# A change to a kernel

A Trainium2 kernel in Tile. Each change is traced through the code before it is run; then its result is given, and at the end why.

## The inputs

From the reference program:

~~~python
D_MODEL = 1024
BATCH = 1
SEQ = 1024
DEPTH = 1
CHUNK = 64
Q_BLOCK = 128
HEAD_DIM = 64
MIX_WIDTH = D_MODEL
A_WIDTH = MIX_WIDTH // 2
B_WIDTH = MIX_WIDTH - A_WIDTH
A_HEADS = A_WIDTH // HEAD_DIM
B_HEADS = B_WIDTH // HEAD_DIM
KV_LATENT = 128
IDX_HEADS = 4
IDX_DIM = 32
TOPK_MAX = 256
NUM_BUCKETS = 32
MAX_DISTANCE = 128
ROPE_BASE = 10000.0
RMS_EPS = 1e-6
GN_EPS = 1e-5
FFN_HIDDEN = ((-(-(8 * D_MODEL) // 3) + 255) // 256) * 256
IN_SIZES = [A_WIDTH, KV_LATENT, IDX_HEADS * IDX_DIM, IDX_DIM, IDX_HEADS,
            B_WIDTH, B_WIDTH, B_WIDTH, B_WIDTH]
IN_WIDTH = sum(IN_SIZES)
IN_OFFSETS = [int(o) for o in np.cumsum(IN_SIZES)[:-1]]
kernel_name = "hybrid_dsa_retention_chunk_causal"
_drawn_inputs = setup_inputs
def setup_inputs(seed: int = 0) -> dict:
    key = jax.random.key(seed)
    ks = jax.random.split(key, 20)
    f32 = jnp.float32
    def nrm(k, shape, fan_in):
        return jax.random.normal(k, shape, f32) * fan_in ** -0.5
    def gain(k, shape):
        return 1.0 + 0.02 * jax.random.normal(k, shape, f32)
    return {
        "x": jax.random.normal(ks[0], (BATCH, SEQ, D_MODEL), f32),
        "norm1_w": gain(ks[1], (DEPTH, D_MODEL)),
        "w_in": nrm(ks[2], (DEPTH, D_MODEL, IN_WIDTH), D_MODEL),
        "q_norm_w": gain(ks[3], (DEPTH, HEAD_DIM)),
        "k_norm_w": gain(ks[4], (DEPTH, HEAD_DIM)),
        "kv_norm_w": gain(ks[5], (DEPTH, KV_LATENT)),
        "w_uk": nrm(ks[6], (DEPTH, KV_LATENT, HEAD_DIM), KV_LATENT),
        "w_uv": nrm(ks[7], (DEPTH, KV_LATENT, HEAD_DIM), KV_LATENT),
        "rel_bias": 0.1 * jax.random.normal(ks[8], (NUM_BUCKETS, A_HEADS), f32),
        "ret_gn_w": gain(ks[9], (DEPTH, B_WIDTH)),
        "ret_gn_b": 0.02 * jax.random.normal(ks[10], (DEPTH, B_WIDTH), f32),
        "w_out": nrm(ks[11], (DEPTH, MIX_WIDTH, D_MODEL), MIX_WIDTH),
        "norm2_w": gain(ks[12], (DEPTH, D_MODEL)),
        "w_gate": nrm(ks[13], (DEPTH, D_MODEL, FFN_HIDDEN), D_MODEL),
        "w_up": nrm(ks[14], (DEPTH, D_MODEL, FFN_HIDDEN), D_MODEL),
        "w_down": nrm(ks[15], (DEPTH, FFN_HIDDEN, D_MODEL), FFN_HIDDEN),
    }
def setup_inputs(seed=0):
    import zlib
    import numpy as np
    out = dict(_drawn_inputs(seed))
    spreads = {}
    factors = {'q_norm_w': 8.0,
     'k_norm_w': 8.0,
     'kv_norm_w': 8.0,
     'rel_bias': 8.0,
     'ret_gn_w': 31.586,
     'ret_gn_b': 29.857,
     'norm2_w': 13.065}
    for name, (base, spread) in spreads.items():
        noise = np.random.default_rng([zlib.crc32(name.encode()), seed]).standard_normal(out[name].shape)
        drawn = base * np.exp(spread * noise) if base else spread * noise
        out[name] = __import__('jax').numpy.asarray(drawn.astype(out[name].dtype))
    for name, factor in factors.items():
        out[name] = (out[name] * factor).astype(out[name].dtype)
    return out
~~~

## The kernel

This version passes the check below. Parts that the changes do not touch are left out, as marked.

~~~python
import numpy as np
import concourse.bass as bass
import concourse.tile as tile
from concourse import mybir
F32 = mybir.dt.float32
F32R = mybir.dt.float32r
BF16 = mybir.dt.bfloat16
U32 = mybir.dt.uint32
AF = mybir.ActivationFunctionType
OP = mybir.AluOpType
AX = mybir.AxisListType
PSUM = bass.MemoryType.PSUM
S, D = 1024, 1024
NB = 8
KT = 8
H = 8
DH = 64
TOPK = 256
FFN = 2816
NH = FFN // 128
RMS_EPS = 1e-6
GN_EPS = 1e-5
C_Q, C_C, C_QB, C_KB, C_VB, C_GB = 0, 512, 804, 1316, 1828, 2340
NEG = -1.0e30
BIG = 3.0e38
SUB = 2
# ... lines 27 to 46 left out
    bits = np.tile((np.uint32(1) << np.arange(32, dtype=np.uint32))[None, :], (128, 1))
    eye = np.eye(128, dtype=f)
# ... lines 49 to 65 left out
def extent(v):
    lo = v.offset % v.ap[0][0] if v.ap[0][0] else 0
# ... lines 68 to 81 left out
class Thread:
    def __init__(self, limit, lanes, gate):
        self.limit, self.lanes, self.gate, self.queue, self.active = limit, lanes, gate, [], []
    def fill(self):
        while self.queue and len(self.active) < self.lanes:
            self.active.append(self.queue.pop(0))
        return self.active
class Layer:
    def __init__(self, tc, a, out, stack):
        self.tc, self.nc, self.a, self.out = tc, Engines(self, tc.nc), a, out
        self.clock = {"tensor": 0.0}
        self.busy = {"vector": [], "scalar": [], "gpsimd": []}
        self.issued_at, self.at, self.floor, self.issued = 0.0, 0.0, 0.0, 0
        self.written, self.touched, self.rings = {}, {}, {}
        self.x = a["x"][0]
        self.w_in, self.w_out = a["w_in"][0], a["w_out"][0]
# ... lines 98 to 103 stand in the diff
        ring.append(t[:].tensor.name)
        if len(ring) > bufs:
            self.written[ring[-1]] = [(0, 1 << 30, self.touched.get(ring[-1 - bufs], 0.0), "")]
        return t
    def pd(self, n=512):
        return self.new(self.ps, [128, 512], F32, "d", self.nd)[:, :n]
    def pt(self, n=512):
# ... lines 111 to 122 stand in the diff
        return self.new(self.per, [128, n], dt, tag, bufs)
    def first_loads(self):
        nc, a = self.nc, self.a
        self.half = self.sb([128, 16], tag="half")
        nc.vector.memset(self.half, -0.5)
        nc.scalar.activation(self.small(2, "ss2")[:, 0:1], self.half[:, 0:1], AF.Square)
        self.x_load(0, (nc.sync, nc.sync))
        self.n1 = self.sb([128, KT], tag="n1")
        nc.sync.dma_start(self.n1, a["n1"])
        warm = self.junk()
        nc.vector.memset(warm, 0.0)
        p = self.pd()
        for _ in range(WARM):
            nc.tensor.matmul(p, warm[:, :128], warm[:, :512], start=True, stop=True)
        self.x_load(1, (nc.scalar, nc.scalar))
# ... lines 138 to 147 left out
        self.eye = self.sb([128, 128], tag="eye")
# ... lines 149 to 163 left out
    def constants2(self):
        nc, a = self.nc, self.a
        self.cos = self.st([128, NB, 32], tag="cos")
        self.sin = self.st([128, NB, 32], tag="sin")
        nc.scalar.dma_start(self.cos, a["cos"])
        nc.scalar.dma_start(self.sin, a["sin"])
        self.causal = self.st([128, 128], tag="causal")
        nc.scalar.dma_start(self.causal, a["causal"])
        self.gnw = self.st([128, 512], tag="gnw")
        self.gnb = self.st([128, 512], tag="gnb")
        nc.scalar.dma_start(self.gnw, a["ret_gn_w"].to_broadcast([128, 512]))
        nc.scalar.dma_start(self.gnb, a["ret_gn_b"].to_broadcast([128, 512]))
# ... lines 176 to 190 stand in the diff
            nc.vector.tensor_tensor(bias[:, h:h + 4], bias[:, h:h + 4], far[:, h:h + 4, None].to_broadcast([128, 4, 256]),
                                    op=OP.subtract)
            if h == 4:
                nc.vector.memset(bias[0:64, :, 192:256], NEG)
                self.bias = bias
            yield
    def rsqrt(self, out, ssum, eps, more=None):
        nc = self.nc
        w = ssum.shape[1]
        t = self.small(16, "rq")[:, :w]
        if more is None:
            nc.vector.tensor_scalar(t, ssum, eps, None, op0=OP.add)
        else:
            nc.vector.tensor_scalar(t, ssum, more, eps, op0=OP.add, op1=OP.add)
        nc.gpsimd.tensor_tensor(out, t, self.half[:, :w], op=OP.pow)
    def wpair(self):
        return (self.sb([128, 2336], F32R, tag="whi", bufs=2), self.sb([128, 2336], F32R, tag="wlo", bufs=2))
    def chunk(self, parts, n):
        step = 4 if n <= 256 else 2
# ... lines 210 to 214 left out
    def pieces(self, loads, step, n, rows):
        nc = self.nc
        first, self.warm = not self.warm, True
        hi, lo = self.wpair()
        hi = hi[:, :rows * n].rearrange("p (k n) -> p k n", n=n)
        lo = lo[:, :rows * n].rearrange("p (k n) -> p k n", n=n)
        def fill():
            late = None
            for i, parts in enumerate(loads):
                if late:
# ... lines 225 to 231 stand in the diff
                    o += w
                ks = slice(i * step, i * step + step)
                sub = step // SUB if step % SUB == 0 else step
                for k0 in range(0, step, sub):
                    ks = slice(i * step + k0, i * step + k0 + sub)
                    if late:
                        late()
                    if first and i == 0:
                        nc.vector.tensor_copy(hi[:, ks, :], raw[:, k0:k0 + sub, :])
                    else:
                        nc.scalar.activation(hi[:, ks, :], raw[:, k0:k0 + sub, :], AF.Copy)
                    late = lambda ks=ks, raw=raw, k0=k0: nc.vector.tensor_tensor(
                        lo[:, ks, :], raw[:, k0:k0 + sub, :], hi[:, ks, :].bitcast(F32), op=OP.subtract)
# ... lines 245 to 250 stand in the diff
        hi = self.Thi[:, ks, slot, :]
        self.nc.scalar.activation(hi, v, AF.Copy)
        self.nc.vector.tensor_tensor(self.Tlo[:, ks, slot, :], v, hi.bitcast(F32), op=OP.subtract)
    def transpose_in(self, src, slot, g, scale=None):
        nc = self.nc
        p = self.pt()
# ... lines 257 to 262 left out
    def scale_in(self, p, slot, g, scale):
        nc = self.nc
        for k in range(4):
            kk = 4 * g + k
            nc.scalar.activation(self.Thi[:, kk, slot, :], p[:, k * 128:k * 128 + 128], AF.Identity,
                                 scale=scale[:, kk:kk + 1])
        for k in range(4):
            kk = 4 * g + k
            nc.vector.scalar_tensor_tensor(self.Tlo[:, kk, slot, :], p[:, k * 128:k * 128 + 128],
# ... lines 272 to 278 stand in the diff
            self.at = self.clock["tensor"] + 4.0
            self.go("root", self.x_weigh(b))
    def x_weigh(self, b):
        for g in range(2):
            x = self.xr[b][g].rearrange("p (k n) -> p k n", n=128)
            self.nc.vector.tensor_tensor(x, x, self.n1[:, 4 * g:4 * g + 4, None].to_broadcast([128, 4, 128]), op=OP.mult)
# ... lines 285 to 287 left out
    def x_block(self, b):
        nc = self.nc
        self.until(lambda: b < 4 or b in self.weighed, "root")
        for g in range(2):
            if b < 4:
                self.scale_in(self.xr[b][g], b, g, self.n1)
            else:
                self.split_in(self.xr[b][g], b % 4, g)
        if 4 <= b < NB - 2:
            self.x_load(b + 2, (nc.scalar, nc.scalar))
    def x_stats(self, b):
        nc = self.nc
        x = [self.ma[2 * (b % 2) + s] for s in range(2)]
        for s in range(2):
            nc.sync.dma_start(x[s], self.x[b * 128:(b + 1) * 128, 512 * s:512 * s + 512])
        yield
        ss = self.small(2, "ss2")
        for s in range(2):
            nc.scalar.activation(self.waste(512), x[s], AF.Square, scale=D ** -0.5, accum_out=ss[:, s:s + 1])
        self.rsqrt(self.rstd[:, b:b + 1], ss[:, 0:1], RMS_EPS, ss[:, 1:2])
        self.rooted.add(b)
        yield
        nc.vector.tensor_scalar(self.rsh[:, b:b + 1], self.rstd[:, b:b + 1], 0.5, None, op0=OP.mult)
        nc.vector.tensor_scalar(self.sqk[:, b, :], self.sqk[:, b, :], self.rstd[:, b:b + 1], None, op0=OP.mult)
        self.scaled.add(b)
        yield
    def stats(self, b):
        job = self.x_stats(b)
        self.at = self.clock["tensor"]
        next(job)
        self.go("root", job)
    def token_major(self, p, slot, w):
        nc = self.nc
        hi, lo = w
        for k in range(KT):
# ... lines 323 to 325 left out
            self.tick()
    def post_idx(self, b, p):
        nc = self.nc
        self.until(lambda: b in self.rooted and self.keyed >= b - 2, "root", "key")
        self.until(lambda: b < 6 or b - 4 in self.scored, "key", "sel")
        ci = self.st([128, 292], tag="ci", bufs=2)
# ... lines 332 to 338 stand in the diff
        nc = self.nc
        ss = self.small(2, "ssc")
        rc = self.small(2, "rc")
        nc.scalar.activation(self.waste(128), ci[:, :128], AF.Square, accum_out=ss[:, 0:1])
        self.rsqrt(rc[:, 0:1], ss[:, 0:1], 128 * RMS_EPS)
        pc = self.pt(128)
        nc.tensor.transpose(pc, ci[:, 0:128], self.eye)
        ct = self.st([128, 128], tag="ct", bufs=2)
        nc.scalar.activation(ct, pc, AF.Identity, scale=self.kvw)
# ... lines 348 to 351 left out
        nc.scalar.activation(kv, pk, AF.Identity, scale=rc[:, 0:1])
# ... lines 353 to 370 left out
        nc.scalar.activation(self.ikT[:, c], ptr[:, 128:256], AF.Copy)
        nc.vector.tensor_tensor(self.ikT[64:128, c], ptr[64:128, 128:256], self.ikT[64:128, c].bitcast(F32),
                                op=OP.subtract)
        self.keyed = b
        yield
    def post_q(self, b, c, p):
# ... lines 377 to 383 stand in the diff
        nc.scalar.activation(sq, q, AF.Square)
        ss = self.small(4, "ssq")
        nc.vector.tensor_reduce(ss, sq.rearrange("p (h d) -> p h d", d=DH), axis=AX.X, op=OP.add)
        self.rsqrt(self.rq[:, b, 4 * c:4 * c + 4], ss, DH * RMS_EPS)
        self.qready.add((b, c))
    def post_qk(self, b, pr, p):
# ... lines 390 to 392 left out
        for u in range(4):
            col = (0 if u < 2 else 8) + 2 * pr + (u % 2)
            nc.scalar.activation(z[:, u * 64:u * 64 + 64], p[:, u * 64:u * 64 + 64], AF.Identity,
                                 scale=self.sqk[:, b, col:col + 1])
        z4 = z.rearrange("p (u s d) -> p u s d", s=2, d=32)
        t = self.st([128, 256], tag="t1", bufs=2)
        t4 = t.rearrange("p (u s d) -> p u s d", s=2, d=32)
# ... lines 400 to 418 left out
        nc.scalar.activation(sg, p, AF.Tanh, scale=self.rsh[:, b:b + 1])
# ... lines 420 to 422 left out
        while (b, c) not in self.normed:
# ... lines 424 to 428 left out
    def retention(self, i, b, pr, r, v):
# ... lines 430 to 447 left out
        py = self.pt(256)
        st = self.state[:, pr, :]
# ... lines 450 to 462 left out
            self.mb[b] = self.mtile("mb", b)
# ... lines 464 to 485 left out
        nc.vector.tensor_tensor(yf, yf, self.gnw[:, c], op=OP.mult)
        nc.vector.tensor_tensor(yf, yf, self.gnb[:, c], op=OP.add)
        self.normed.add((b, pr // 2))
        yield
    def scores(self, b):
        nc = self.nc
# ... lines 492 to 498 stand in the diff
        self.scored.add(b)
# ... lines 500 to 520 stand in the diff
                    nc.vector.tensor_scalar(s, rl, self.iw[:, b, 0:1], 0.0, op0=OP.mult, op1=OP.add)
                else:
                    nc.vector.scalar_tensor_tensor(s, rl, self.iw[:, b, h:h + 1], s, op0=OP.mult, op1=OP.add)
                yield
        nc.vector.memset(sc[0:64, n - 64:n], -BIG)
    def topk(self, bs):
# ... lines 527 to 535 left out
        for i, b in enumerate(bs):
            junk = self.junk()
            n = (b + 1) * 128
            nc.vector.tensor_scalar(junk[:, :n], self.sc[b], 0.0, 0.0, op0=OP.is_ge, op1=OP.add,
                                    accum_out=cnt[:, i:i + 1])
# ... lines 541 to 546 left out
        for bit in range(30, -1, -1):
            for i, b in enumerate(bs):
                nc.scalar.activation(self.junk()[:, :(b + 1) * 128], self.sc[b], AF.Sign, bias=cd[:, i:i + 1].bitcast(F32),
                                     accum_out=cnt[:, i:i + 1])
# ... lines 551 to 563 left out
        for i, b in enumerate(bs):
            nc.vector.tensor_scalar(self.junk()[:, :(b + 1) * 128], self.sc[b], t[:, i:i + 1], 0.0, op0=OP.is_gt, op1=OP.add,
                                    accum_out=cnt[:, i:i + 1])
# ... lines 567 to 569 left out
        for i, b in enumerate(bs):
# ... lines 571 to 583 left out
            nc.vector.tensor_scalar(self.sc[b], c, -NEG, NEG, op0=OP.mult, op1=OP.add)
            yield
    def attention(self, b):
        nc = self.nc
        n = (b + 1) * 128
        near = min(n, 256)
# ... lines 590 to 596 stand in the diff
        nc.vector.tensor_tensor(qd.rearrange("p (h d) -> p h d", d=DH), self.q[b].rearrange("p (h d) -> p h d", d=DH),
                                self.rq[:, b, :, None].to_broadcast([128, H, DH]), op=OP.mult)
        yield
        p = self.pt()
        for hp in range(H // 2):
            nc.tensor.transpose(p[:, hp * 128:hp * 128 + 128], qd[:, hp * 128:hp * 128 + 128], self.eye)
        pv = p.rearrange("p (h n) -> p h n", n=128)
        dst = qT.rearrange("p (h s n) -> p h s n", s=2, n=128)
        half = [slice(64 * s, 64 * s + 64) for s in range(2)]
        for s in range(2):
            nc.scalar.activation(dst[half[s], :, s, :], pv[half[s]], AF.Identity, scale=self.qw[half[s]])
        for s in range(2):
            nc.vector.scalar_tensor_tensor(dst[half[1 - s], :, s, :], pv[half[s]], self.qw[half[s]],
                                           dst[half[s], :, s, :].bitcast(F32), op0=OP.mult, op1=OP.subtract)
        yield
        self.qused.add(b)
        nm = self.small(16, "nm", bufs=2)
        sums = self.small(8, "sums", bufs=2)
        last = None
# ... lines 616 to 622 stand in the diff
            for s in range(2):
                h = 2 * hp + s
                pl = self.new(self.ps, [128, self.lmax], F32, "l", 1)[:, :n]
                for c0 in range(0, n, 512):
                    w = min(512, n - c0)
                    for i, kk in enumerate((self.kkhi, self.kklo)):
# ... lines 629 to 645 left out
            todo = None
            for j0 in range(0, b + 1, 2):
                nj = min(2, b + 1 - j0)
                p = self.pt(nj * 256)
                for j in range(nj):
# ... lines 651 to 658 stand in the diff
                    self.pv(b, pa, *todo)
                todo = (j0, nj, ph, plo)
                self.busyL = j0 + nj <= b
                yield
            self.pv(b, pa, *todo)
# ... lines 664 to 670 stand in the diff
        p = self.pt()
        for hp in range(H // 2):
            nc.tensor.transpose(p[:, hp * 128:hp * 128 + 128], wide[:, hp * 128:hp * 128 + 128], self.eye)
        nc.vector.tensor_tensor(self.ma[b], self.ma[b], p, op=OP.mult)
        yield
        self.done.add(b)
# ... lines 677 to 683 stand in the diff
            c = slice(128 * hp, 128 * hp + 128)
            nc.vector.tensor_tensor(self.ma[b][low, c], pa[low, 0:128], t[low], op=OP.add)
            nc.vector.tensor_tensor(self.ma[b][high, c], pa[high, 128:256], t[high], op=OP.add)
        return add
    def pv(self, b, pa, j0, nj, ph, plo):
# ... lines 689 to 692 left out
    def select(self, bs):
        for b in bs:
            while b >= 4 and b - 2 not in self.done:
                yield
            yield from self.scores(b)
        yield from self.topk(bs)
        self.selected.update(bs)
    def charge(self, name, op, args, kw):
# ... lines 701 to 709 left out
        elif name in ("scalar", "sync"):
# ... lines 711 to 718 left out
        for v in aps:
            lo, hi = extent(v)
# ... lines 721 to 731 left out
        self.at = max(self.at, end)
# ... lines 733 to 754 left out
    def go(self, name, gen):
        self.threads[name].queue.append([gen, self.at])
    def step(self, th, job):
        n = self.issued
        back, self.at = self.at, job[1]
# ... lines 760 to 763 left out
    def tick(self):
        for th in self.threads.values():
            more = True
            while more:
                more = False
                for job in list(th.fill()):
                    now = self.clock["tensor"]
                    if job[1] + th.gate <= now and self.backlog() <= th.limit and self.step(th, job):
                        more = True
# ... lines 773 to 777 left out
    def drain(self, *names):
        idle = lambda: not any(self.threads[n].queue or self.threads[n].active for n in names)
        self.until(idle, *(names if names == ("w",) else self.threads))
    def evacuate(self):
        self.at = self.clock["tensor"]
    def plan(self):
        gu = lambda j: lambda: self.chunk([(self.w_gate, 128 * j, 128), (self.w_up, 128 * j, 128)], 256)
        col = lambda parts, n: lambda: self.chunk(parts, n)
        row = lambda r, g, c: lambda: self.chunk_rows(self.w_down, 128 * r, g, 512 * c)
        for half in range(2):
            for kind, parts, n in self.in_plan(half):
                yield col(parts, n)
        for half in range(2):
# ... lines 791 to 798 stand in the diff
        if self.wnext is None:
            self.wnext, fill = next(self.wplan)()
            self.go("w", fill)
        self.drain("w")
        w = self.wnext
        f = next(self.wplan, None)
        if f:
            self.wnext, fill = f()
            self.at = self.clock["tensor"]
            self.go("w", fill)
        return w
    def in_plan(self, half):
        kinds = {"q": C_Q, "v": C_VB, "g": C_GB}
        plan = [("idx", [(self.w_in, C_C, 292)], 292)]
        for kind, i in PLAN[half]:
            if kind == "qk":
                parts = [(self.w_in, C_QB + 128 * i, 128), (self.w_in, C_KB + 128 * i, 128)]
            else:
                parts = [(self.w_in, kinds[kind] + 256 * i, 256)]
            plan.append(((kind, i), parts, 256))
        return plan
    def in_proj(self, half, hook, start):
        bs = [4 * half + i for i in range(4)]
        plan = self.in_plan(half)
        for i, (kind, _, n) in enumerate(plan):
# ... lines 824 to 852 left out
                    self.post_g(b, kind[1], p)
            if i in start:
                start[i]()
    def out_prep(self, b):
# ... lines 857 to 868 stand in the diff
            for b in bs:
                p = self.pd(256)
                self.token_major(p, b % 4, w)
                xs = self.x1[b][c // 2][:, 256 * (c % 2):256 * (c % 2) + 256]
# ... lines 873 to 880 stand in the diff
        nc = self.nc
        x1 = self.x1[b]
        ss = self.small(2, "ss2")
        rs = self.small(1, "rs2", bufs=2)
        for s in range(2):
            nc.scalar.activation(self.waste(512), x1[s], AF.Square, accum_out=ss[:, s:s + 1])
        self.rsqrt(rs, ss[:, 0:1], D * RMS_EPS, ss[:, 1:2])
        xn = self.sb([128, 1024], tag="wraw", bufs=3)
# ... lines 889 to 894 stand in the diff
            hh = self.st([128, 4, 512], F32R, tag="hh", bufs=1)
            hl = self.st([128, 4, 512], F32R, tag="hl", bufs=1)
            for j in range(g):
                hi, lo = self.weights()
                ps = [self.pd(), self.pd()]
# ... lines 900 to 911 left out
                th = self.st([128, 512], tag="th")
                nc.scalar.activation(th, ps[0], AF.Tanh, scale=0.5)
                nc.vector.scalar_tensor_tensor(th, th, 1.0, ps[0], op0=OP.add, op1=OP.mult)
                nc.vector.tensor_tensor(th, th, ps[1], op=OP.mult)
                nc.scalar.activation(hh[:, j, :], th, AF.Copy, scale=0.5)
# ... lines 917 to 941 stand in the diff
        self.Tlo = self.sb([128, KT, 4, 128], F32R, tag="Tlo")
        self.rstd = self.sb([128, NB], tag="rstd")
# ... lines 944 to 953 stand in the diff
        self.groups = [(0, 4), (4, 4), (8, 4), (12, 4), (16, 4), (20, 2)]
        self.made = self.kept = self.gates = self.gated = 0
        self.normed, self.qready, self.qused, self.scored = set(), set(), set(), set()
# ... lines 957 to 1004 stand in the diff
def build(tc, a, out):
    from contextlib import ExitStack
    with ExitStack() as stack:
        Layer(tc, a, out, stack).run()
# ... lines 1009 to 1024 left out
~~~

## The check

Each version is built for the chip and then run in the instruction-level simulator with its race detector on. The run must end, and the outputs must be finite and agree with the reference within bounds. A version can fail by a data race, a semaphore race, a deadlock, NaN or inf, wrong values, a read of memory that it has not written, or a refusal by the build. The simulator fills memory that was never written with NaN and refuses most reads of bytes that still belong to an earlier tile. Tile gives a tile its slot at its first write; tiles of one tag take their slots in the order in which the code first writes them, while other ready work may be reordered; a deadlock over slots is found when the kernel is built.

## Change 1, to the kernel above

~~~diff
--- before.py
+++ after.py
@@ -98,6 +98,7 @@
         self.w_gate, self.w_up, self.w_down = a["w_gate"][0], a["w_up"][0], a["w_down"][0]
         pool = lambda n, **k: stack.enter_context(tc.tile_pool(name=n, **k))
         self.per = pool("per", bufs=1)
+        self.early = None
     def new(self, pool, shape, dt, tag, bufs):
         t = pool.tile(shape, dt, tag=tag, name=tag, bufs=bufs)
         ring = self.rings.setdefault(tag, [])
@@ -111,12 +112,14 @@
         return self.new(self.ps, [128, 512], F32, "t", self.nt)[:, :n]
     def sb(self, shape, dt=F32, tag=None, bufs=1):
         return self.new(self.per, shape, dt, tag, bufs)
+    def at_(self, shape, dt=F32, tag=None, bufs=1):
+        return self.new(self.early, shape, dt, tag, bufs)
     def st(self, shape, dt=F32, tag=None, bufs=1):
         return self.new(self.stage, shape, dt, tag, bufs)
     def L(self, n):
         return self.st([128, self.lmax], tag="L", bufs=2)[:, :n]
     def junk(self):
-        return self.sb([128, 1024], BF16, tag="junk")
+        return self.at_([128, 1024], BF16, tag="junk")
     def waste(self, n):
         return self.sb([128, 512], BF16, tag="waste")[:, :n]
     def small(self, n, tag, dt=F32, bufs=4):
@@ -176,15 +179,15 @@
         self.n2 = self.sb([128, KT], tag="n2")
         nc.scalar.dma_start(self.n2, a["norm2_w"].rearrange("o (k p) -> p (o k)", p=128))
         nc.vector.tensor_scalar(self.n2, self.n2, D ** 0.5, None, op0=OP.mult)
-        self.bits = self.sb([128, 32], U32, tag="bits")
+        self.bits = self.at_([128, 32], U32, tag="bits")
         nc.scalar.dma_start(self.bits, a["bits"])
         self.big = self.sb([128, 1], tag="big")
         nc.vector.memset(self.big, BIG)
     def bias_tables(self):
         nc, a = self.nc, self.a
-        far = self.sb([128, 8], tag="far")
+        far = self.at_([128, 8], tag="far")
         nc.scalar.dma_start(far, a["rel_bias"][15:16, :].to_broadcast([128, 8]))
-        bias = self.sb([128, H, 256], tag="bias")
+        bias = self.at_([128, H, 256], tag="bias")
         nc.scalar.dma_start(bias, a["near"])
         yield
         for h in (0, 4):
@@ -225,7 +228,7 @@
                     late()
                     late = None
                 tag, bufs = ("sc", 2) if first and i == 3 else ("wraw", 3)
-                raw = self.sb([128, 1024], tag=tag, bufs=bufs)[:, :step * n].rearrange("p (k n) -> p k n", n=n)
+                raw = (self.at_ if tag == "sc" else self.sb)([128, 1024], tag=tag, bufs=bufs)[:, :step * n].rearrange("p (k n) -> p k n", n=n)
                 o = 0
                 for src, w in parts:
                     nc.sync.dma_start(raw[:, :, o:o + w], src.rearrange("(k p) n -> p k n", p=128))
@@ -245,6 +248,54 @@
                     yield
             late()
         return (hi, lo), fill()
+    def quad(self, pr, n):
+        got = self.quads.setdefault(pr, [])
+        while len(got) < n and pr < NH // 2:
+            r, c = divmod(len(got), 2)
+            q = self.st([128, 2, 4, 128], tag="quad", bufs=6)
+            for u, w in enumerate((self.w_gate, self.w_up)):
+                self.nc.sync.dma_start(q[:, u], w[512 * c:512 * c + 512, 256 * pr + 128 * r:256 * pr + 128 * r + 128]
+                                       .rearrange("(k p) n -> p k n", p=128))
+            got.append(q)
+        return got
+    def factor(self, pr, m):
+        nc = self.nc
+        q = self.quad(pr, 4)
+        if m == 0:
+            self.quad(pr + 1, 2)
+        new = lambda: self.st([128, 2, 4, 128], tag="S", bufs=2)
+        add = lambda out, a, b, op: nc.vector.tensor_tensor(out, a, b, op=op)
+        if m == 2:
+            self.s1, self.s2 = new(), new()
+            add(self.s1, q[2], q[3], OP.add)
+            add(self.s2, self.s1, q[0], OP.subtract)
+            return self.s2
+        if m == 3:
+            return self.s1
+        if m == 4:
+            s3 = new()
+            add(s3, q[0], q[2], OP.subtract)
+            return s3
+        if m == 5:
+            add(self.s2, q[1], self.s2, OP.subtract)
+            return self.s2
+        return q[{0: 0, 1: 1, 6: 3}[m]]
+    def chunk_parts(self, items):
+        nc = self.nc
+        hi, lo = [t[:, :1024 * len(items)].rearrange("p (i u k n) -> p i u k n", u=2, k=4, n=128) for t in self.wpair()]
+        def fill():
+            late = None
+            for i, (pr, m) in enumerate(items):
+                if late:
+                    late()
+                src = self.factor(pr, m)
+                nc.scalar.activation(hi[:, i], src, AF.Copy)
+                late = lambda i=i, src=src: nc.vector.tensor_tensor(lo[:, i], src, hi[:, i].bitcast(F32), op=OP.subtract)
+                if m in (5, 6):
+                    self.quad(pr + 1, m - 2)
+                yield
+            late()
+        return (hi, lo), fill()
     def split_in(self, src, slot, g):
         v = src.rearrange("p (k n) -> p k n", n=128)
         ks = slice(4 * g, 4 * g + 4)
@@ -272,7 +323,7 @@
                                            scale[:, kk:kk + 1], self.Thi[:, kk, slot, :].bitcast(F32),
                                            op0=OP.mult, op1=OP.subtract)
     def x_load(self, b, queues):
-        xr = self.xr[b] = [self.sb([128, 512], tag="mb_", bufs=8) for _ in range(2)]
+        xr = self.xr[b] = [self.at_([128, 512], tag="mb_", bufs=8) for _ in range(2)]
         for s in range(2):
             queues[s].dma_start(xr[s], self.a["xt"][b, :, 512 * s:512 * s + 512])
         if b >= 4:
@@ -332,7 +383,7 @@
         nc.scalar.activation(ci, p, AF.Identity, scale=self.rstd[:, b:b + 1])
         nc.vector.tensor_scalar(self.iw[:, b, :], ci[:, 288:292], 0.5, None, op0=OP.mult)
         if b >= 2:
-            self.iq[b] = self.sb([128, 128], tag="iq", bufs=4)
+            self.iq[b] = self.at_([128, 128], tag="iq", bufs=4)
             nc.vector.tensor_copy(self.iq[b], ci[:, 128:256])
         self.go("key", self.keys(b, ci))
     def keys(self, b, ci):
@@ -377,7 +428,7 @@
         nc = self.nc
         if c == 0:
             self.until(lambda: b < 4 or b - 4 in self.qused, *self.threads)
-            self.q[b] = self.sb([128, 512], tag="q", bufs=4)
+            self.q[b] = self.at_([128, 512], tag="q", bufs=4)
         q = self.q[b][:, c * 256:(c + 1) * 256]
         nc.scalar.activation(q, p, AF.Identity, scale=self.rstd[:, b:b + 1])
         sq = self.st([128, 256], tag="t1", bufs=2)
@@ -492,7 +543,7 @@
         n = (b + 1) * 128
         while self.keyed < b:
             yield
-        dup = self.sb([128, 512], tag="rl", bufs=2)
+        dup = self.at_([128, 512], tag="rl", bufs=2)
         nc.vector.tensor_copy(dup.rearrange("p (h r d) -> p h r d", r=4, d=32),
                               self.iq[b].rearrange("p (h d) -> p h d", d=32)[:, :, None, :].to_broadcast([128, 4, 4, 32]))
         yield
@@ -500,21 +551,21 @@
         pq = self.pt()
         for h in range(4):
             nc.tensor.transpose(pq[:, h * 128:h * 128 + 128], dup[:, h * 128:h * 128 + 128], self.eye)
-        iqT = self.sb([128, 512], F32R, tag="iqT", bufs=1)
+        iqT = self.at_([128, 512], F32R, tag="iqT", bufs=1)
         nc.scalar.activation(iqT, pq, AF.Copy)
         for r0 in (32, 96):
             r = slice(r0, r0 + 32)
             nc.vector.tensor_tensor(iqT[r], pq[r], iqT[r].bitcast(F32), op=OP.subtract)
         yield
         yield
-        sc = self.sb([128, 1024], tag="sc", bufs=2)[:, :n]
+        sc = self.at_([128, 1024], tag="sc", bufs=2)[:, :n]
         self.sc[b] = sc
         for c0 in range(0, n, 512):
             w = min(512, n - c0)
             for h in range(4):
                 p = self.pt(w)
                 nc.tensor.matmul(p, iqT[:, h * 128:h * 128 + 128], self.ikT[:, c0:c0 + w], start=True, stop=True)
-                rl = self.sb([128, 512], tag="rl", bufs=2)[:, :w]
+                rl = self.at_([128, 512], tag="rl", bufs=2)[:, :w]
                 nc.scalar.activation(rl, p, AF.Relu, scale=32 ** -0.5)
                 s = sc[:, c0:c0 + w]
                 if h == 0:
@@ -590,7 +641,7 @@
         far = n - near
         while self.bias is None or b >= 2 and b not in self.selected:
             yield
-        qT = self.sb([128, 1024], F32R, tag="qT", bufs=1)
+        qT = self.at_([128, 1024], F32R, tag="qT", bufs=1)
         while not {(b, 0), (b, 1)} <= self.qready:
             yield
         qd = self.L(512)
@@ -616,7 +667,7 @@
         for hp in range(H // 2):
             bias = self.bias[:, 2 * hp:2 * hp + 2, 256 - near:]
             if b >= 2:
-                mb = self.sb([128, 2, 256], tag="mb")
+                mb = self.at_([128, 2, 256], tag="mb")
                 nc.vector.tensor_tensor(mb, bias, self.sc[b][:, None, far:n].to_broadcast([128, 2, near]), op=OP.add)
                 bias = mb
             Ls = []
@@ -651,8 +702,8 @@
                     for s in range(2):
                         nc.tensor.transpose(p[:, (2 * j + s) * 128:(2 * j + s + 1) * 128],
                                             Ls[s][:, (j0 + j) * 128:(j0 + j + 1) * 128], self.eye)
-                ph = self.sb([128, 512], F32R, tag="ph", bufs=2)[:, :nj * 256]
-                plo = self.sb([128, 512], F32R, tag="plo", bufs=2)[:, :nj * 256]
+                ph = self.at_([128, 512], F32R, tag="ph", bufs=2)[:, :nj * 256]
+                plo = self.at_([128, 512], F32R, tag="plo", bufs=2)[:, :nj * 256]
                 nc.scalar.activation(ph, p, AF.Copy)
                 nc.vector.tensor_tensor(plo, p, ph.bitcast(F32), op=OP.subtract)
                 if todo:
@@ -664,7 +715,7 @@
             last = self.heads_out(b, hp, pa)
         rec = self.small(8, "rec", bufs=2)
         nc.vector.reciprocal(rec, sums)
-        wide = self.sb([128, 512], tag="rl", bufs=2)
+        wide = self.at_([128, 512], tag="rl", bufs=2)
         nc.scalar.activation(wide.rearrange("p (h d) -> p h d", d=DH), rec[:, :, None].to_broadcast([128, H, DH]), AF.Copy)
         yield
         last()
@@ -677,7 +728,7 @@
     def heads_out(self, b, hp, pa):
         nc = self.nc
         low, high = slice(0, 64), slice(64, 128)
-        t = self.sb([128, 128], tag="oT")
+        t = self.at_([128, 128], tag="oT")
         nc.scalar.activation(t[low], pa[high, 0:128], AF.Copy)
         nc.scalar.activation(t[high], pa[low, 128:256], AF.Copy)
         def add():
@@ -791,8 +842,13 @@
             for c in range(4):
                 yield col([(self.w_out, 256 * c, 256)], 256)
             for j0, g in self.groups:
-                for j in range(g):
-                    yield gu(j0 + j)
+                if half == 0:
+                    for j in range(g):
+                        yield gu(j0 + j)
+                else:
+                    parts = [(j0 // 2 + i, m) for i in range(g // 2) for m in range(7)]
+                    for i in range(0, len(parts), 2):
+                        yield lambda i=i, parts=parts: self.chunk_parts(parts[i:i + 2])
                 for c in range(2):
                     yield row(j0, g, c)
     def weights(self):
@@ -857,12 +913,12 @@
         nc = self.nc
         self.split_in(self.ma[b], b % 4, 0)
         self.transpose_in(self.mb[b], b % 4, 1)
-        self.x1[b] = [self.mtile("ma", b), self.mtile("mb", b)]
-        for s in range(2):
-            nc.sync.dma_start(self.x1[b][s], self.x[b * 128:(b + 1) * 128, 512 * s:512 * s + 512])
-    def out_proj(self, half):
-        nc = self.nc
-        bs = [4 * half + i for i in range(4)]
+    def x1_load(self, b, tiles):
+        self.x1[b] = tiles
+        for s in range(2):
+            self.nc.sync.dma_start(self.x1[b][s], self.x[b * 128:(b + 1) * 128, 512 * s:512 * s + 512])
+    def out_proj(self, bs, norm):
+        nc = self.nc
         late = []
         for c in range(4):
             w = self.weights()
@@ -873,8 +929,8 @@
                 self.evacuate()
                 nc.vector.tensor_tensor(xs, p, xs, op=OP.add)
                 if c == 3:
-                    late.append(self.norm2(b))
-                    if b % 4 in (1, 2, 3):
+                    late.append(norm(b))
+                    if len(late) > 1:
                         late.pop(0)()
         return late
     def norm2(self, b):
@@ -889,6 +945,117 @@
         for s in range(2):
             nc.vector.tensor_scalar(xn[:, 512 * s:512 * s + 512], x1[s], rs, None, op0=OP.mult)
         return lambda: [self.transpose_in(xn[:, 512 * g:512 * g + 512], b % 4, g, self.n2) for g in range(2)]
+    def norm2s(self, b):
+        nc = self.nc
+        x1 = self.x1[b]
+        ss = self.small(2, "ss2")
+        rs = self.small(1, "rs2", bufs=2)
+        for s in range(2):
+            nc.scalar.activation(self.waste(512), x1[s], AF.Square, scale=D ** -0.5, accum_out=ss[:, s:s + 1])
+        self.rsqrt(rs, ss[:, 0:1], RMS_EPS, ss[:, 1:2])
+        xn = self.sb([128, 1024], tag="wraw", bufs=3)
+        for s in range(2):
+            c = slice(512 * s, 512 * s + 512)
+            nc.vector.scalar_tensor_tensor(xn[:, c], x1[s], rs, self.n2row[:, c], op0=OP.mult, op1=OP.mult)
+        return lambda: self.turned(b, xn)
+    def split_part(self, m, t, src):
+        c = slice(128 * t, 128 * t + 128)
+        self.nc.scalar.activation(self.Phi[:, m, :, c], src, AF.Copy)
+        self.nc.vector.tensor_tensor(self.Plo[:, m, :, c], src, self.Phi[:, m, :, c].bitcast(F32), op=OP.subtract)
+    def turned(self, b, xn):
+        nc = self.nc
+        x = self.st([128, 8, 128], tag="cc", bufs=2)
+        for g in range(2):
+            p = self.pt()
+            for k in range(4):
+                nc.tensor.transpose(p[:, k * 128:k * 128 + 128], xn[:, 512 * g + k * 128:512 * g + k * 128 + 128], self.eye)
+            nc.scalar.activation(x[:, 4 * g:4 * g + 4, :], p.rearrange("p (k n) -> p k n", n=128), AF.Copy)
+        if b < 6:
+            self.xa = x
+            for g in range(2):
+                self.split_part(g, b - 4, x[:, 4 * g:4 * g + 4, :])
+            return
+        (a1, a2), (b1, b2) = [(y[:, 0:4, :], y[:, 4:8, :]) for y in (self.xa, x)]
+        t1, t2, t3, t4 = [self.st([128, 4, 128], tag=n) for n in ("p1", "u2", "u3", "p5")]
+        sub = lambda out, p, q: nc.vector.tensor_tensor(out, p, q, op=OP.subtract)
+        sub(t1, b1, a1)
+        sub(t2, b2, t1)
+        self.split_part(2, b - 6, t2)
+        self.split_part(3, b - 6, t1)
+        sub(t3, b2, b1)
+        self.split_part(4, b - 6, t3)
+        sub(t4, a2, t2)
+        self.split_part(5, b - 6, b2)
+        self.split_part(6, b - 6, t4)
+    def silu(self, gate, up, hh, hl):
+        nc = self.nc
+        th = self.st([128, 512], tag="th")
+        nc.scalar.activation(th, gate, AF.Tanh, scale=0.5)
+        nc.vector.scalar_tensor_tensor(th, th, 1.0, gate, op0=OP.add, op1=OP.mult)
+        nc.vector.tensor_tensor(th, th, up, op=OP.mult)
+        nc.scalar.activation(hh, th, AF.Copy, scale=0.5)
+        nc.vector.scalar_tensor_tensor(hl, th, 0.5, hh.bitcast(F32), op0=OP.mult, op1=OP.subtract)
+    def gate_up(self, part, late, hh, hl):
+        nc = self.nc
+        flat = lambda c: c.rearrange("p i n -> p (i n)")
+        two = lambda p: p.rearrange("p (u n) -> p u n", n=256)
+        keep = lambda name: self.st([128, 2, 256], tag=name)
+        for m in range(7):
+            hi, lo = part()
+            if m in (0, 1, 3):
+                bank = two(self.pd())
+                if m == 0:
+                    X = bank
+                if m == 3:
+                    Z = bank
+            else:
+                bank = Z if m == 5 else X
+            for u in range(2):
+                for k in range(4):
+                    first = m in (0, 1, 3) and u == 0 and k == 0
+                    for i, (w, t) in enumerate(((hi, self.Phi), (hi, self.Plo), (lo, self.Phi))):
+                        nc.tensor.matmul(bank[:, u, :], w[:, u, k, :], t[:, m, k, :], start=first and i == 0,
+                                         stop=(k == 3 and i == 2), skip_group_check=True)
+                    self.tick()
+                if m == 1 and u == 0 and late:
+                    late.pop(0)()
+            self.evacuate()
+            if m == 0:
+                p1 = keep("p1")
+                nc.scalar.activation(p1, X, AF.Copy)
+            elif m == 1:
+                c1 = self.st([128, 2, 2, 256], tag="cc", bufs=2)
+                nc.vector.tensor_tensor(c1[:, :, 0, :], bank, p1, op=OP.add)
+            elif m == 2:
+                u2 = keep("u2")
+                nc.scalar.activation(u2, X, AF.Copy)
+            elif m == 3:
+                p5 = keep("p5")
+                nc.scalar.activation(p5, Z, AF.Copy)
+            elif m == 4:
+                u3 = keep("u3")
+                nc.scalar.activation(u3, X, AF.Copy)
+                c2 = self.st([128, 2, 2, 256], tag="cc", bufs=2)
+                nc.vector.tensor_tensor(c2[:, :, 1, :], u3, p5, op=OP.add)
+            elif m == 5:
+                nc.vector.tensor_tensor(c1[:, :, 1, :], Z, u2, op=OP.add)
+                self.silu(flat(c1[:, 0]), flat(c1[:, 1]), hh[:, 0, :], hl[:, 0, :])
+            else:
+                nc.scalar.activation(c2[:, :, 0, :], X, AF.Copy)
+                self.silu(flat(c2[:, 0]), flat(c2[:, 1]), hh[:, 1, :], hl[:, 1, :])
+    def ffn_fast(self, late):
+        both = [self.sb([128, 4096], F32R, tag=t).rearrange("p (i j n) -> p i j n", i=2, n=512) for t in ("Thi", "Tlo")]
+        for i, (j0, g) in enumerate(self.groups):
+            hh, hl = [t[:, i % 2] for t in both]
+            ready = []
+            def part():
+                if not ready:
+                    hi, lo = self.weights()
+                    ready.extend((hi[:, i], lo[:, i]) for i in range(hi.shape[1]))
+                return ready.pop(0)
+            for pr in range(g // 2):
+                self.gate_up(part, late, hh[:, 2 * pr:2 * pr + 2, :], hl[:, 2 * pr:2 * pr + 2, :])
+            self.down(1, j0, g, hh, hl)
     def ffn(self, half, late, last):
         nc = self.nc
         for j0, g in self.groups:
@@ -917,25 +1084,28 @@
                 nc.vector.scalar_tensor_tensor(hl[:, j, :], th, 0.5, hh[:, j, :].bitcast(F32), op0=OP.mult, op1=OP.subtract)
             if j0 == self.groups[-1][0]:
                 last()
-            for c in range(2):
-                hi, lo = self.weights()
-                for t0 in (0, 2):
-                    ps = [self.pd(), self.pd()]
-                    for js in (range(g - 1), range(g - 1, g)):
-                        for i in range(2):
-                            ts = slice(128 * (t0 + i), 128 * (t0 + i) + 128)
-                            for j in js:
-                                nc.tensor.matmul(ps[i], hh[:, j, ts], hi[:, j, :], start=(j == 0), stop=False)
-                                nc.tensor.matmul(ps[i], hh[:, j, ts], lo[:, j, :], start=False, stop=False)
-                                nc.tensor.matmul(ps[i], hl[:, j, ts], hi[:, j, :], start=False, stop=(j == g - 1))
-                                self.tick()
-                    self.evacuate()
+            self.down(half, j0, g, hh, hl)
+    def down(self, half, j0, g, hh, hl):
+        nc = self.nc
+        for c in range(2):
+            hi, lo = self.weights()
+            for t0 in (0, 2):
+                ps = [self.pd(), self.pd()]
+                for js in (range(g - 1), range(g - 1, g)):
                     for i in range(2):
-                        b = 4 * half + t0 + i
-                        xs = self.x1[b][c]
-                        nc.vector.tensor_tensor(xs, ps[i], xs, op=OP.add)
-                        if j0 == self.groups[-1][0]:
-                            nc.scalar.dma_start(self.out[0, b * 128:(b + 1) * 128, 512 * c:512 * c + 512], xs)
+                        ts = slice(128 * (t0 + i), 128 * (t0 + i) + 128)
+                        for j in js:
+                            nc.tensor.matmul(ps[i], hh[:, j, ts], hi[:, j, :], start=(j == 0), stop=False)
+                            nc.tensor.matmul(ps[i], hh[:, j, ts], lo[:, j, :], start=False, stop=False)
+                            nc.tensor.matmul(ps[i], hl[:, j, ts], hi[:, j, :], start=False, stop=(j == g - 1))
+                            self.tick()
+                self.evacuate()
+                for i in range(2):
+                    b = 4 * half + t0 + i
+                    xs = self.x1[b][c]
+                    nc.vector.tensor_tensor(xs, ps[i], xs, op=OP.add)
+                    if j0 == self.groups[-1][0]:
+                        nc.scalar.dma_start(self.out[0, b * 128:(b + 1) * 128, 512 * c:512 * c + 512], xs)
     def run(self):
         nc = self.nc
         self.Thi = self.sb([128, KT, 4, 128], F32R, tag="Thi")
@@ -944,10 +1114,6 @@
         self.rsh = self.sb([128, NB], tag="rsh")
         self.iw = self.sb([128, NB, 4], tag="iw")
         self.rq = self.sb([128, NB, 8], tag="rq8")
-        self.V = self.sb([128, NB, 128], F32R, tag="V")
-        self.kkhi = self.sb([128, 1024], F32R, tag="kkhi")
-        self.kklo = self.sb([128, 1024], F32R, tag="kklo")
-        self.ikT = self.sb([128, 1024], F32R, tag="ikT")
         self.q, self.sc, self.ma, self.mb, self.v, self.mv_, self.iq, self.x1 = {}, {}, {}, {}, {}, {}, {}, {}
         self.xr, self.bias = {}, None
         self.threads = {n: Thread(*v) for n, v in THREADS.items()}
@@ -957,48 +1123,69 @@
         self.busyL = self.warm = False
         self.rooted, self.scaled, self.weighed = set(), set(), set()
         self.selected, self.done, self.keyed = set(), set(), -1
-        self.wplan, self.wnext = self.plan(), None
+        self.wplan, self.wnext, self.quads = self.plan(), None, {}
         self.body()
     def body(self):
         nc = self.nc
-        with self.tc.tile_pool(name="s12", bufs=1, reuse_waits="tile") as self.stage, \
-                self.tc.tile_pool(name="p12", bufs=1, space=PSUM, reuse_waits="tile") as self.ps:
-            self.nd, self.nt = 3, 4
-            self.state = self.st([128, 4, 128], tag="state")
-            nc.vector.memset(self.state, 0.0)
-            self.lmax = 512
-            self.first_loads()
+        from contextlib import ExitStack
+        sbuf = lambda n: self.tc.tile_pool(name=n, bufs=1, reuse_waits="tile")
+        psum = lambda n: self.tc.tile_pool(name=n, bufs=1, space=PSUM, reuse_waits="tile")
+        with sbuf("early") as self.early:
+            with sbuf("s12") as self.stage, psum("p12") as self.ps:
+                self.first_stages()
+            with sbuf("s34") as self.stage, psum("p34") as self.ps:
+                self.nd, self.nt = 3, 3
+                self.lmax = 1024
+                for b in range(4, NB):
+                    self.ma[b] = self.mtile("ma", b)
+                    self.go("att", self.attention(b))
+                late = self.out_proj(range(4), self.norm2)
+                self.ffn(0, late, lambda: (self.drain("sel", "att"), [self.out_prep(b) for b in range(4, NB)]))
+        with sbuf("s5") as self.stage, psum("p5") as self.ps:
+            self.nd, self.nt = 6, 2
+            for b in range(4, NB):
+                self.x1_load(b, [self.st([128, 512], tag="x1", bufs=8) for _ in range(2)])
+            self.Phi = self.st([128, 7, 4, 256], F32R, tag="Phi")
+            self.Plo = self.st([128, 7, 4, 256], F32R, tag="Plo")
+            self.n2row = self.st([128, 1024], tag="S", bufs=2)
+            nc.scalar.dma_start(self.n2row, self.a["norm2_w"].to_broadcast([128, 1024]))
+            late = self.out_proj((4, 6, 5, 7), self.norm2s)
+            self.ffn_fast(late)
+    def first_stages(self):
+        nc = self.nc
+        self.kkhi = self.at_([128, 1024], F32R, tag="kkhi")
+        self.kklo = self.at_([128, 1024], F32R, tag="kklo")
+        self.ikT = self.at_([128, 1024], F32R, tag="ikT")
+        self.V = self.at_([128, NB, 128], F32R, tag="V")
+        self.nd, self.nt = 3, 4
+        self.state = self.st([128, 4, 128], tag="state")
+        nc.vector.memset(self.state, 0.0)
+        self.lmax = 512
+        self.first_loads()
+        for b in range(4):
+            self.ma[b] = self.mtile("ma", b)
+        def tables():
+            self.constants2()
+            for b in range(4, NB):
+                self.go("root", self.x_stats(b))
+            self.go("bias", self.bias_tables())
+            self.go("sel", self.select([2, 3]))
+            for b in range(4, NB):
+                self.go("sel", self.select([b]))
+        def begin():
             for b in range(4):
-                self.ma[b] = self.mtile("ma", b)
-            def tables():
-                self.constants2()
-                for b in range(4, NB):
-                    self.go("root", self.x_stats(b))
-                self.go("bias", self.bias_tables())
-                self.go("sel", self.select([2, 3]))
-                for b in range(4, NB):
-                    self.go("sel", self.select([b]))
-            def begin():
-                for b in range(4):
-                    self.go("att", self.attention(b))
-            self.in_proj(0, lambda b: self.x_block(b + 4), {0: tables, 1: begin})
-            self.in_proj(1, lambda b: (self.drain("ret", "att"), self.out_prep(b - 4)), {})
-        with self.tc.tile_pool(name="s34", bufs=1, reuse_waits="tile") as self.stage, \
-                self.tc.tile_pool(name="p34", bufs=1, space=PSUM, reuse_waits="tile") as self.ps:
-            self.nd, self.nt = 3, 3
-            self.lmax = 1024
-            for b in range(4, NB):
-                self.ma[b] = self.mtile("ma", b)
                 self.go("att", self.attention(b))
-            late = self.out_proj(0)
-            self.ffn(0, late, lambda: (self.drain("sel", "att"), [self.out_prep(b) for b in range(4, NB)]))
-            late = self.out_proj(1)
-            self.ffn(1, late, lambda: None)
+        def prep(b):
+            self.drain("ret", "att")
+            self.out_prep(b)
+            self.x1_load(b, [self.mtile("ma", b), self.mtile("mb", b)])
+        self.in_proj(0, lambda b: self.x_block(b + 4), {0: tables, 1: begin})
+        self.in_proj(1, lambda b: prep(b - 4), {})
     def mtile(self, kind, b):
         if kind == "mb":
-            return self.sb([128, 512], tag="mb_", bufs=8)
+            return self.at_([128, 512], tag="mb_", bufs=8)
         if b < 4:
-            return self.sb([128, 512], tag="maA", bufs=4)
+            return self.at_([128, 512], tag="maA", bufs=4)
         return self.st([128, 512], tag="maB", bufs=4)
 _INS = ["x", "norm1_w", "w_in", "q_norm_w", "k_norm_w", "kv_norm_w", "w_uk", "w_uv", "rel_bias",
         "ret_gn_w", "ret_gn_b", "w_out", "norm2_w", "w_gate", "w_up", "w_down"]
~~~

### Trace

1. The diff in order.
   - Pool `early` and helper `at_` are added. Tags `junk`, `bits`, `far`, `bias`, `sc`, `mb_`, `iq`, `q`, `rl`, `iqT`, `qT`, `mb`, `ph`, `plo`, `oT`, `maA`, `V`, `kkhi`, `kklo` and `ikT` move to it.
   - `quad`, `factor` and `chunk_parts` are new: tag `quad` has 6 slots and `S` has 2. The second half's plan yields seven products per feature pair.
   - `x1_load` is split from `out_prep`; `out_proj` takes a block list and a norm function.
   - `norm2s`, `split_part`, `turned`, `silu`, `gate_up` and `ffn_fast` are new. They use `Phi`/`Plo` [128,7,4,256], tag `cc` (2 slots), and tags `p1`, `u2`, `u3`, `p5`, `th` (1 slot each).
   - `down` is factored out. `body` opens `early`, then `s12`/`p12` and `s34`/`p34` inside it, then `s5`/`p5` with 6+2 PSUM tiles.

2. Pool moves. Does anything use `early` after it closes? The `s5` stage calls `out_proj`, `norm2s`, `turned`, `gate_up` and `down`. They use `st`, `sb`, `pd`, `pt` and `small`; `junk` and `mtile` are not among them. `out_prep` for blocks 4 to 7 runs in `ffn(0)`'s `last`, before the close, and its results sit in `Thi`/`Tlo` in `per`. Closed.

3. Is the seven-product algebra right? `divmod(len(got), 2)` gives q0=A11, q1=A12, q2=A21, q3=A22 (feature half, contraction half). `factor` yields S2=A21+A22-A11 at m=2, S1 at 3, A11-A21 at 4, A12-S2 at 5 and A22 at 6. `turned` stores a1, a2, T2=b2-T1, T1=b1-a1, b2-b1, b2, and a2-T2 in the same order. X runs P1, then P1+P6, then +P7, then +A22(a2-T2), which is C21. C11=P2+P1, C22=u3+P5, C12=(P5+P3)+u2. All four blocks match. Token columns also agree: blocks 4 and 5 fill the first half, 6 and 7 the second, and order `(4, 6, 5, 7)` pairs 4 with 6 and 5 with 7.

4. Do the accumulation bits hold with two 256-column groups in one bank? At m=0 only u=0, k=0, i=0 has `start`. The Trainium skill's PSUM page says this clears the bank's bits, so u=1's first write overwrites, and later writes without it accumulate. m=2, 4 and 6 add to X, and m=5 adds to Z. ScalarE reads between do not alter the bits. PSUM is 6+2=8 banks. Three `d` tiles per pair fit in six.

5. Weight staging. Does `quad` run out? m=0 holds 4+2=6 tiles. The seventh is requested after m=5's factor is computed; q0's last read was m=4. The eighth comes at m=6, with q1 and q2 already finished. The ninth and tenth come at the next pair's m=0, after `late()` issues q3's subtraction. Tag `S` holds `n2row` and `s1`, then `s2`; `n2row`'s last reads, in `norm2s(7)`, precede the m=2 chunk's fill. In-place S4 follows S2's `late()`. The last chunk of group (20,2) has one item, and `hi.shape[1]` is then 1. No fault.

6. Space in `s5`, in bytes: Phi and Plo 57344, `x1` 16384, `quad` 24576, `S` 8192, `cc` 8192, four keeps 8192, `th` 2048: 124928. Printed large `per` tiles: Thi/Tlo 32768, `whi`/`wlo` 37376, `wraw` 12288, `waste` 1024, `eye` 512: 83968. The sum is 208896 against about 212,800 usable. The roughly 3,900 left must hold the small tiles: `half`, `n1`, `n2`, `rstd`, `rsh`, `iw`, `rq8` and `big` come to about 600, plus the small rings. Several allocations stand in omitted lines, so the total cannot be completed and no refusal is shown.

7. When are the `late` entries run? In `out_proj` at c=3: block 4 appends; 6 appends and `turned(4)` runs; 5 appends and `turned(6)` runs; 7 appends and `turned(5)` runs. The returned list holds one entry, `turned(7)`. `gate_up` runs it in its first call at `if m == 1 and u == 0 and late`. Data needs are met: m=0 and m=1 read parts 0 and 1, filled by blocks 4 and 5, and m=2 comes after the call.

8. What tags does `turned(7)` use there? `t1, t2, t3, t4 = [self.st([128, 4, 128], tag=n) for n in ("p1", "u2", "u3", "p5")]`, with `bufs=1`. At the end of m=0 the code has already run `p1 = keep("p1")` and `nc.scalar.activation(p1, X, AF.Copy)`. First writes of tag `p1` therefore run: `t1` of `turned(6)`, the kept P1, `t1` of `turned(7)`. Kept P1 holds the only slot until its last read, `nc.vector.tensor_tensor(c1[:, :, 0, :], bank, p1, op=OP.add)`, traced after all of m=1. So `sub(t1, b1, a1)` of `turned(7)` waits for the c1 addition.

9. Can the c1 addition be hoisted ahead of that subtraction, since other ready work may be reordered? Its bank operand needs only the u=1 matmuls of m=1, which do not read what `turned(7)` writes. Its output is a `cc` tile and the addition is that tile's first write, so it needs a slot. `cc` first writes run: x4, x6, x5, x7, c1. With two slots, x4 and x6 leave after `turned(6)`, and x5 and x7 take both. x5 is `self.xa`, read as a1 in `sub(t1, b1, a1)` and as a2 in `sub(t4, a2, t2)`. x7 is read as b1 in that same `t1` subtraction. Neither slot can come free before the subtraction has run.

10. The ring closes: `t1` of `turned(7)` needs the `p1` slot, freed by the c1 addition; the c1 addition needs a `cc` slot, freed only after `t1`. Could `t1` precede kept P1 instead? No: tiles of one tag are first written in code order, and the copy of P1 is coded earlier. The two shapes both hold 512 fp32 per partition, and `new` passes `bufs=1` for that tag, so no second slot exists. The remaining entries of `turned(7)` hang off `t1`.

11. Remaining places: `ffn_fast` retakes `Thi`/`Tlo` at 4096 elements, the old size, after `out_proj`'s last reads. `down` keeps the former loops. Both close.

12. Weighing: algebra, bits and staging hold; space is tight but undecided. The slot cycle between `p1` and `cc` at the first pair's m=1 is certain on every schedule and should be found while slots are assigned in the build. A deadlock is the forecast.

Verdict before the run: it deadlocks (chance of passing: 4 in 100).

### Result

The version deadlocked.

~~~text
DeadlockException: Deadlock detected!
Tile p1_11789 (needed by I-11793, InstTensorTensor from kernel.py::76) is waiting for a slot of tag 'p1' (without tag= or offset=, a tile's tag is its name) of pool 's5' (bufs=1); all of that tag's slots are held by p1_11761.
Tile cc_11819 (needed by I-11820, InstTensorTensor from kernel.py::76) is waiting for a slot of tag 'cc' (without tag= or offset=, a tile's tag is its name) of pool 's5' (bufs=2); all of that tag's slots are held by cc_11710, cc_11776.
Tile quad_11923 (needed by I-11924, InstDMACopy from kernel.py::76) is waiting for a slot of tag 'quad' (without tag= or offset=, a tile's tag is its name) of pool 's5' (bufs=6); all of that tag's slots are held by quad_11507, quad_11510, quad_11513, quad_11835, quad_11901, quad_11920.
Tile whi_11889 (needed by I-11900, InstActivation from kernel.py::76) is waiting for a slot of tag 'whi' (without tag= or offset=, a tile's tag is its name) of pool 'per' (bufs=2); all of that tag's slots are held by whi_11729, whi_11824.
Tile wraw_12267 (needed by I-12268, InstDMACopy from kernel.py::76) is waiting for a slot of tag 'wraw' (without tag= or offset=, a tile's tag is its name) of pool 'per' (bufs=3); all of that tag's slots are held by wraw_12171, wraw_12202, wraw_12246.
Tile S_12039 (needed by I-12040, InstTensorTensor from kernel.py::76) is waiting for a slot of tag 'S' (without tag= or offset=, a tile's tag is its name) of pool 's5' (bufs=2); all of that tag's slots are held by S_12005, S_12006.
If the tiles on a line above must be live at the same time, raise bufs= for their tag or give some of them another tag.
  line 1208, in kernel: with tile.TileContext(nc) as tc:
~~~

## Trying a fix

Step 10 found this ring: p1_11789 is `t1` of `turned(7)`, p1_11761 the kept P1, cc_11819 is `c1`, and cc_11710 and cc_11776 are x5 and x7. The other four waits follow from it. `turned(7)` must be written before `keep("p1")`.

~~~diff
--- before.py
+++ after.py
@@ -1018,5 +1018,5 @@
                                          stop=(k == 3 and i == 2), skip_group_check=True)
                     self.tick()
-                if m == 1 and u == 0 and late:
+                if m == 0 and u == 0 and late:
                     late.pop(0)()
             self.evacuate()
~~~

With `m == 0`, `turned(7)` comes before `keep("p1")`: its `t1` finds the slot free after `turned(6)`, and x5 and x7 leave before `c1` is written. The m=0 matmuls read only part 0, filled by blocks 4 and 5. The transposes use other banks. The `quad` and `S` counts close once the ring is open. The remaining risk is values, which a build stopped at the deadlock may have hidden. Chance of passing: 85 in 100.

The patched version passed the check.

The run confirms that calling `turned(7)` at m=0 opens the ring; it was not run on a chip. The patch cures the fault, and values and space passed too. In the code's order, 12 matmuls of `gate_up` now precede the transposes of `turned(7)`, where 36 did. A second slot for `p1`, at 2048 bytes more per partition, or another tag for `t1`, would also open the ring by the slot order; the left-out allocations decide whether there is room for more bytes.

## Why change 1 failed

The deciding rule is in the code (`bufs=1`, `bufs=2`) and the stated slot order: one tag's tiles are first written in code order. Before the change the deferred closure of `norm2` ran `transpose_in` into `Thi` and `Tlo`, and the pool `s5`, which holds the tags `p1` and `cc` of this ring, did not exist, so this ring could not form.

On a chip. The build stops while the instructions are being ordered, so no program exists and nothing reaches a chip.

The trace in hindsight. The forecast was right, by the true cause. Steps 7 to 10 decided it.

Step 9 is false in "needs only the u=1 matmuls of m=1": the addition reads the whole bank, so the u=0 matmuls count too; the cycle is unchanged. Step 10 is false in "The remaining entries of `turned(7)` hang off `t1`": `sub(t3, b2, b1)` and the splits of parts 4 and 5 do not read it; only parts 2, 3 and 6 do.

The sum of step 6, 208896 bytes, recounts from printed lines; the full total depends on left-out ones. The patched version has the same tiles and passed, so the space was enough. Its pass also bears out the algebra and the weight staging of steps 3 and 5.

To carry over. When a change calls a deferred closure between the write and the last read of a kept tile, list each tag that the closure writes and whose slots, one or more, the kept tiles fill. Then check that the reads that free them need no slot that is held until those writes of the closure have run.
